# A change to a kernel

A Trainium2 kernel in Tile for eight cores. Each change is traced through the code before it is run; then its result is given, and at the end why.

## The inputs

From the reference program:

~~~python
D_MODEL = 1024
BATCH = 1
SEQ = 256
DEPTH = 1
SSM_EXPAND = 1
D_INNER = SSM_EXPAND * D_MODEL
SSM_HEAD_DIM = 64
SSM_HEADS = D_INNER // SSM_HEAD_DIM
SSM_GROUPS = 4
D_STATE = 128
CONV_K = 4
CONV_DIM = D_INNER + 2 * SSM_GROUPS * D_STATE
SSD_CHUNK = 128
DT_MIN = 1e-3
DT_MAX = 1e-1
NSA_HEAD_DIM = 64
NSA_HEADS = D_MODEL // NSA_HEAD_DIM
NSA_GROUPS = 4
NSA_REP = NSA_HEADS // NSA_GROUPS
NSA_WIDTH = NSA_HEADS * NSA_HEAD_DIM
NSA_KV_WIDTH = NSA_GROUPS * NSA_HEAD_DIM
CMP_BLOCK = 32
CMP_STRIDE = 16
CMP_HIDDEN = 2 * NSA_HEAD_DIM
SEL_BLOCK = 64
SEL_TOPN = 8
WINDOW = 256
Q_BLOCK = 64
N_EXPERTS = 32
TOP_K = 4
D_EXPERT = D_MODEL
SWIGLU_ALPHA = 1.702
SWIGLU_LIMIT = 7.0
NORM_EPS = 1e-5
IN_WIDTHS = (
    D_INNER,
    CONV_DIM,
    SSM_HEADS,
    NSA_WIDTH,
    NSA_KV_WIDTH, NSA_KV_WIDTH,
    NSA_KV_WIDTH, NSA_KV_WIDTH,
    NSA_KV_WIDTH, NSA_KV_WIDTH,
    3 * NSA_HEADS,
    2 * D_MODEL,
)
IN_DIM = int(sum(IN_WIDTHS))
~~~

The reference program's inputs, by name, type and shape, before any split over the cores:

~~~text
x: bfloat16 [1, 256, 1024]
mix_norm_w: bfloat16 [1, 1024]
w_in: bfloat16 [1, 1024, 7744]
conv_w: bfloat16 [1, 4, 2048]
conv_b: bfloat16 [1, 2048]
dt_bias: bfloat16 [1, 16]
a_log: bfloat16 [1, 16]
d_skip: bfloat16 [1, 16]
ssm_norm_w: bfloat16 [1, 1024]
cmp_pos_k: bfloat16 [1, 32, 64]
cmp_w1_k: bfloat16 [1, 2048, 128]
cmp_w2_k: bfloat16 [1, 128, 64]
cmp_pos_v: bfloat16 [1, 32, 64]
cmp_w1_v: bfloat16 [1, 2048, 128]
cmp_w2_v: bfloat16 [1, 128, 64]
w_branch_ssm: bfloat16 [1, 1024, 1024]
w_branch_nsa: bfloat16 [1, 1024, 1024]
w_out: bfloat16 [1, 1024, 1024]
ffn_norm_w: bfloat16 [1, 1024]
router_w: bfloat16 [1, 1024, 32]
router_b: bfloat16 [1, 32]
w_gate_up: bfloat16 [1, 32, 1024, 2048]
b_gate_up: bfloat16 [1, 32, 2048]
w_down: bfloat16 [1, 32, 1024, 1024]
b_down: bfloat16 [1, 32, 1024]
final_norm_w: bfloat16 [1024]
~~~

## The kernel

This version passes the check below. Parts that the changes do not touch are left out, as marked.

~~~python
from contextlib import ExitStack
from concourse import mybir
import concourse.bass as bass
AF = mybir.ActivationFunctionType
ALU = mybir.AluOpType
AX = mybir.AxisListType
BF = mybir.dt.bfloat16
F32 = mybir.dt.float32
G8 = [list(range(8))]
EPS = 1e-5
NEG = -1e30
CAP = 64
OVER = 192
PRE = (12, 2, 3)
NCH = 29
def input_shard_spec():
    return {}
def kernel(tc, ins, outs):
    nc = tc.nc
    V, S, T, GP, SY = nc.vector, nc.scalar, nc.tensor, nc.gpsimd, nc.sync
    pid = nc.partition_id()
    grp = pid // 2
    par = pid % 2
    ds = bass.ds
    def dep(a, b):
        tc.add_manual_dep(
            a.ins, b.ins.name,
            mybir.DependencyInfo(mybir.DependencyClass.Sync, mybir.DependencyReason.DATA),
            reason="prefetch depth",
        )
    def after(a, b):
        tc.add_manual_dep(
            a.ins, b.ins.name,
            mybir.DependencyInfo(mybir.DependencyClass.NoSync, mybir.DependencyReason.DATA),
            reason="engine order",
        )
    def bcast(cc, i, dst, src):
        inc = cc.remote_dma_broadcast_einops(dst, src, remote_sem=cc.sems[i], repeat="R p f -> S p R f")
        cc.wait_inc(cc.sems[i], inc, acquire=[dst])
    wp = tc.sbuf_pool(name="wch", bufs=NCH)
    sp = tc.sbuf_pool(name="perm", bufs=1)
    with wp as wpool, sp as pool, ExitStack() as mixst, ExitStack() as ccst:
        def tl(shape, dt, name):
            return pool.tile(shape, dt, name=name)
        ptl = tl
        biasw = tl([128, 2048], BF, "biasw")
        bdn = tl([128, 1024], BF, "bdn")
        x2sb = tl([128, 2, 128], F32, "x2sb")
        cols = tl([128, 64], F32, "cols")
        rows3 = tl([128, 384], BF, "rows3")
        nwrow, ffrow, fwrow = (rows3[:, 128 * i:128 * i + 128] for i in range(3))
        ident = tl([128, 128], BF, "ident")
        selE = tl([128, 4, CAP], BF, "selE")
        heT = tl([128, 8, 4 * CAP], BF, "heT")
        CT = tl([128, 4, 256], BF, "CT")
        clT = tl([128, 256], BF, "clT")
        x2af = tl([128, 8, 194], F32, "x2af")
        x2all = x2af[:].bitcast(BF)
        Gm = tl([128, 4, 2, CAP], BF, "Gm")
        Cb = tl([128, 2, 4, 2 * CAP], BF, "Cb")
        iota = tl([128, 2, CAP], BF, "iota")
        tpos = tl([128, 2, 4], F32, "tpos")
        r2 = tl([128, 2], F32, "r2")
        cl = tl([128, 2, 4], F32, "cl")
        clb = tl([128, 2, 4], BF, "clb")
        cnti = tl([128, 33], mybir.dt.int32, "cnti")
        msk = tl([128, 2, 32], BF, "msk")
        comb = tl([128, 2, 32], F32, "comb")
        ustr = tl([128, 128], BF, "ustr")
        onesb = tl([128, 128], BF, "onesb")
        zt2 = tl([128, 128], BF, "zt2")
        GP.memset(zt2[:], 0.0)
        mhalf = tl([128, 2], F32, "mhalf")
        GP.memset(mhalf[:], -0.5)
        mix = mixst.enter_context(tc.sbuf_pool(name="mix", bufs=1))
        def tl(shape, dt, name):
            return mix.tile(shape, dt, name=name)
        def tg(shape, dt, name, tag):
            return mix.tile(shape, dt, name=name, tag=tag)
        hist = []
        wgt = []
        def load(dst, src, gate=None):
            d = SY.dma_start(out=dst, in_=src)
            if gate is not None:
                dep(d, gate)
            n = len(hist)
            depth = 4 if n < 20 else 3
            if n >= depth:
                dep(d, hist[-depth])
            hist.append(d)
        def prefetch(count, gate=None):
            while count > 0 and len(wgt) < 48:
                e, m = divmod(len(wgt), 12)
                w = ins["w_gate_up"] if m < 8 else ins["w_down"]
                m %= 8
                src = w[0, ds(pid * 4 + e, 1), :, m * 256:(m + 1) * 256].rearrange("o (k p) c -> p (o k) c", p=128)
                if len(wgt) == 47:
                    t = [wpool.tile([128, 4, 256], BF, name="wchunk", tag="wchunk") for _ in range(2)]
                    for i in range(2):
                        load(t[i][:], src[:, 4 * i:4 * i + 4, :], gate)
                else:
                    t = wpool.tile([128, 8, 256], BF, name="wchunk", tag="wchunk")
                    load(t[:], src, gate)
                wgt.append(t)
                count -= 1
                gate = None
        def slot(shape):
            return wpool.tile(shape, BF, name="wchunk", tag="wchunk")
        w_in = ins["w_in"]
        def wcols(dst, off):
            load(dst, w_in[0, :, off].rearrange("(k p) c -> p k c", p=128))
        rowsA = tl([16, 128], BF, "rowsA")
        rowsB = tl([15, 128], BF, "rowsB")
        rowsC = tl([32, 128], BF, "rowsC")
        x_sb = tg([128, 2, 1024], BF, "x_sb", "tA")
        xv = ins["x"][0].rearrange("(a p) d -> a p d", p=128)
        SY.dma_start(out=x_sb[:, 0, :], in_=xv[0])
        S.dma_start(out=x_sb[:, 1, :], in_=xv[1])
        warm = tl([128, 2], F32, "warm")
        S.activation(warm[:], mhalf[:], AF.Square)
        S.dma_start(out=rowsA[0:8, :], in_=ins["mix_norm_w"][0].rearrange("(k p) -> k p", p=128))
        def conv_rows(i):
            o = (pid * 128, grp * 128 + 1024, grp * 128 + 1536)[i]
            SY.dma_start(out=rowsB[4 * i:4 + 4 * i, :], in_=ins["conv_w"][0, :, ds(o, 128)])
            SY.dma_start(out=rowsB[12 + i:13 + i, :], in_=ins["conv_b"][0:1, ds(o, 128)])
        rowsD = tl([128, 422], BF, "rowsD")
        V.memset(rowsD[:], 0.0)
        identf = tl([128, 128], F32, "identf")
        GP.memset(identf[:], 0.0)
        GP.affine_select(out=identf[:], in_=identf[:], compare_op=ALU.not_equal, fill=1.0, base=0,
                         pattern=[[-1, 128]], channel_multiplier=1)
        V.tensor_copy(ident[:], identf[:])
        wdg = tl([128, 8, 8], BF, "wdg")
        xBw = slot([128, 2, 8, 128])
        wxs, wB = xBw[:, 0], xBw[:, 1]
        Cqw = slot([128, 2, 8, 128])
        wC, wq = Cqw[:, 0], Cqw[:, 1]
        wtok = slot([128, 8, 256])
        kvw = slot([128, 2, 8, 128])
        wksw, wkvc = kvw[:, 0], kvw[:, 1]
        wmg = slot([128, 2, 8, 128])
        w1 = slot([128, 2, 8, 128])
        wb2 = slot([128, 2, 8, 128])
        wbs, wbn = wb2[:, 0], wb2[:, 1]
        wo = slot([128, 8, 128])
        w2k = tl([128, 128], BF, "w2k")
        w2v = tl([128, 64], BF, "w2v")
        KV = 4112
        wcols(wdg[:, :, 0:2], ds(pid * 2 + 3072, 2))
        wcols(wxs, ds(pid * 128 + 1024, 128))
        conv_rows(0)
        wcols(wB, ds(grp * 128 + 2048, 128))
        conv_rows(1)
        wcols(wC, ds(grp * 128 + 2560, 128))
        conv_rows(2)
        wcols(wtok[:, :, 128:256], ds(pid * 128, 128))
        wcols(wdg[:, :, 2:8], ds(pid * 6 + 5648, 6))
        wcols(wtok[:, :, 0:64], ds(grp * 64 + KV + 768, 64))
        wcols(wtok[:, :, 64:128], ds(grp * 64 + KV + 1280, 64))
        wcols(wq, ds(pid * 128 + 3088, 128))
        SY.dma_start(out=rowsA[8:16, :], in_=ins["ffn_norm_w"][0].rearrange("(k p) -> k p", p=128))
        wcols(wksw[:, :, 0:64], ds(grp * 64 + KV + 512, 64))
        wcols(wksw[:, :, 64:128], ds(grp * 64 + KV + 1024, 64))
        wcols(wkvc[:, :, 0:64], ds(grp * 64 + KV, 64))
        wcols(wkvc[:, :, 64:128], ds(grp * 64 + KV + 256, 64))
        SY.dma_start(out=rowsC[0:16, :], in_=ins["cmp_pos_k"][0].rearrange("(j r) d -> j (r d)", r=2))
        SY.dma_start(out=rowsC[16:32, :], in_=ins["cmp_pos_v"][0].rearrange("(j r) d -> j (r d)", r=2))
        wcols(wmg[:, 0], ds(pid * 128 + 5696, 128))
        wcols(wmg[:, 1], ds(pid * 128 + 6720, 128))
        SY.dma_start(out=w2k[:, 0:64], in_=ins["cmp_w2_k"][0])
        SY.dma_start(out=w2k[:, 64:128], in_=ins["cmp_w2_k"][0])
        SY.dma_start(out=w2v[:], in_=ins["cmp_w2_v"][0])
        for i, nm in enumerate(("cmp_w1_k", "cmp_w1_v")):
            load(w1[:, i], ins[nm][0, ds(par * 1024, 1024), :].rearrange("(j p) c -> p j c", p=128))
        for t_, nm in ((wbs, "w_branch_ssm"), (wbn, "w_branch_nsa")):
            load(t_, ins[nm][0, :, ds(pid * 128, 128)].rearrange("(k p) c -> p k c", p=128))
        load(wo[:], ins["w_out"][0, :, ds(pid * 128, 128)].rearrange("(k p) c -> p k c", p=128))
        prefetch(PRE[0])
        pp = tc.psum_pool(name="ps", bufs=1)
        ap_ = tc.sbuf_pool(name="tmp", bufs=2)
        with pp as psum, ap_ as tmp:
            def pj(shape, dt=F32):
                return psum.tile(shape, dt, name="pj", tag="pj", bufs=3)
            def ptr(shape, dt=BF):
                return psum.tile(shape, dt, name="ptr", tag="ptr", bufs=2)
            def pS(shape):
                return psum.tile(shape, F32, name="pS", tag="pS", bufs=2)
            ct = ptr([128, 8])
            T.transpose(ct[:], rowsA[0:8, :], ident[0:8, 0:8])
            V.tensor_copy(cols[:, 0:8], ct[:])
            ssx = tl([128, 2], F32, "ssx")
            junk = tl([128, 1024], BF, "junk")
            rx = tl([128, 2], F32, "rx")
            hs_ = tg([128, 2048], BF, "hs_", "tB")
            hT_ = tg([128, 2048], BF, "hT_", "tC")
            hs = hs_[:].rearrange("p (a d) -> p a d", a=2)
            hT = hT_[:].rearrange("p (k t) -> p k t", k=8)
            for a in range(2):
                S.activation(junk[:], x_sb[:, a, :], AF.Square, accum_out=ssx[:, a:a + 1])
                V.tensor_scalar(rx[:, a:a + 1], ssx[:, a:a + 1], 1.0 / 1024, EPS, ALU.mult, ALU.add)
                GP.tensor_tensor(rx[:, a:a + 1], rx[:, a:a + 1], mhalf[:, 0:1], ALU.pow)
                V.tensor_scalar(hs[:, a, :], x_sb[:, a, :], rx[:, a:a + 1], None, ALU.mult)
            for q in range(2):
                tp = ptr([128, 4, 256])
                for a in range(2):
                    for k in range(4):
                        kk = 4 * q + k
                        T.transpose(tp[:, k, a * 128:(a + 1) * 128], hs[:, a, kk * 128:(kk + 1) * 128], ident[:])
                for k in range(4):
                    kk = 4 * q + k
                    if k % 2 == 0:
                        V.tensor_scalar(hT[:, kk, :], tp[:, k, :], cols[:, kk:kk + 1], None, ALU.mult)
                    else:
                        S.activation(hT[:, kk, :], tp[:, k, :], AF.Copy, scale=cols[:, kk:kk + 1])
            ct = ptr([128, 32])
            T.transpose(ct[:, 16:31], rowsB[:], ident[0:15, 0:15])
            V.tensor_copy(cols[:, 16:31], ct[:, 16:31])
            T.transpose(ct[:, 0:16], rowsA[:], ident[0:16, 0:16])
            V.tensor_copy(cols[:, 8:16], ct[:, 8:16])
            for o, n, src in ((384, 2, ins["dt_bias"][0:1, ds(pid * 2, 2)]), (386, 2, ins["a_log"][0:1, ds(pid * 2, 2)]),
                              (388, 2, ins["d_skip"][0:1, ds(pid * 2, 2)]), (390, 32, ins["router_b"][0:1, :]),
                              (0, 128, ins["ssm_norm_w"][0:1, ds(pid * 128, 128)]),
                              (128, 128, ins["ffn_norm_w"][0:1, ds(pid * 128, 128)]),
                              (256, 128, ins["final_norm_w"][ds(pid * 128, 128)].rearrange("(o c) -> o c", o=1))):
                GP.dma_start(out=rowsD[0:1, o:o + n], in_=src)
            triu = tl([128, 128], F32, "triu")
            GP.memset(triu[:], 1.0)
            GP.affine_select(out=triu[:], in_=triu[:], compare_op=ALU.is_ge, fill=0.0, base=0,
                             pattern=[[1, 128]], channel_multiplier=-1)
            mk = tl([128, 3, 128], BF, "mk")
            V.memset(mk[:, 1, :], 0.25)
            V.tensor_scalar(mk[:, 0, :], triu[:], 0.25, None, ALU.mult)
            V.tensor_copy(mk[:, 2, :], mk[:, 0, :])
            V.tensor_sub(ustr[:], triu[:], identf[:])
            onesf = tl([128, 128], F32, "onesf")
            V.memset(onesf[:], 1.0)
            V.memset(onesb[:], 1.0)
            maskb = tl([128, 3, 128], BF, "maskb")
            GP.memset(maskb[:], 0.0)
            for i in (0, 2):
                GP.affine_select(out=maskb[:, i, :], in_=maskb[:, i, :], compare_op=ALU.is_ge, fill=NEG, base=0,
                                 pattern=[[-1, 128]], channel_multiplier=1)
            maskc = tl([128, 2, 16], BF, "maskc")
# ... lines 244 to 259 left out
            rw = tl([128, 32], BF, "rw")
            GP.dma_start(out=rw[:], in_=ins["router_w"][0, ds(pid * 128, 128), :])
            rwf = tl([128, 32], F32, "rwf")
            V.tensor_scalar(rwf[:], rw[:], ffnown[:], None, ALU.mult)
            xop = pj([128, 2, 128])
            for a in range(2):
                T.transpose(xop[:, a, :], xown[:, a, :], identf[:])
# ... lines 267 to 270 left out
            GP.memset(clT[:], 0.0)
            GP.dma_start(out=biasw[0:4, :], in_=ins["b_gate_up"][0, ds(pid * 4, 4), :])
            GP.dma_start(out=bdn[0:4, :], in_=ins["b_down"][0, ds(pid * 4, 4), :])
            GP.iota(iota[:], pattern=[[0, 2], [1, CAP]], base=0, channel_multiplier=0,
                    allow_small_or_imprecise_dtypes=True)
            GP.memset(selE[:], 0.0)
            GP.affine_select(out=selE[:], in_=selE[:], compare_op=ALU.not_equal, fill=1.0, base=0,
                             pattern=[[-1, 4], [0, CAP]], channel_multiplier=1)
            def chan(w):
                ps = pj([128, 256])
                for k in range(8):
                    T.matmul(ps[:], lhsT=w[:, k, :], rhs=hT[:, k, :], start=(k == 0), stop=(k == 7))
                return ps
            prow = pj([128, 422])
            T.matmul(prow[:], lhsT=onesb[:], rhs=rowsD[:], start=True, stop=True)
            V.tensor_copy(bcf[:], prow[:, 384:422])
# ... lines 287 to 290 left out
            z2 = tl([128, 2, 128], F32, "z2")
            pdg = pj([128, 2, 8])
            for a in range(2):
                for k in range(8):
                    T.matmul(pdg[:, a, :], lhsT=hT[:, k, a * 128:(a + 1) * 128], rhs=wdg[:, k, :],
                             start=(k == 0), stop=(k == 7))
            V.tensor_tensor(dtr[:], pdg[:, :, 0:2], bcf[:, 0:2].unsqueeze(1).to_broadcast([128, 2, 2]), ALU.add)
# ... lines 298 to 315 left out
            for i, w in enumerate((wxs, wB, wC)):
                ps = chan(w)
                u = tl([128, 256], F32, f"u{i}")
                cw = 16 + 4 * i
# ... lines 320 to 323 left out
                th = tmp.tile([128, 256], F32, name="thc")
                S.activation(th[:], u[:], AF.Tanh, scale=0.5)
                t = tl([128, 256], BF, f"xT{i}")
                V.scalar_tensor_tensor(t[:], th[:], 1.0, u[:], ALU.add, ALU.mult)
                xT.append(t)
            xsT, BT, CT_ = xT
            for a in range(2):
                ps = pj([128, 256])
                for k in range(8):
                    T.matmul(ps[:], lhsT=hT[:, k, a * 128:(a + 1) * 128], rhs=wtok[:, k, :],
                             start=(k == 0), stop=(k == 7))
                S.copy(vtok[:, a, :], ps[:, 0:128])
                th = tmp.tile([128, 128], F32, name="th")
                S.activation(th[:], ps[:, 128:256], AF.Tanh, scale=0.5)
                V.scalar_tensor_tensor(z2[:, a, :], th[:], 1.0, ps[:, 128:256], ALU.add, ALU.mult)
            pc = pj([128, 2, 2])
            T.matmul(pc[:, 0, :], lhsT=triu[:], rhs=adt[:, 0, :], start=True, stop=True)
            T.matmul(pc[:, 1, :], lhsT=triu[:], rhs=adt[:, 1, :], start=True, stop=False)
            T.matmul(pc[:, 1, :], lhsT=onesf[:], rhs=adt[:, 0, :], start=False, stop=True)
            csc = tl([128, 2, 2], F32, "csc")
            V.tensor_copy(csc[:], pc[:])
            adtb = tl([128, 2, 2, 128], F32, "adtb")
            V.tensor_copy(adtb[:], adt[:].unsqueeze(3).to_broadcast([128, 2, 2, 128]))
            sc = pj([128, 3, 128])
            T.matmul(sc[:, 0:2, :], lhsT=BT[:, 0:128], rhs=CT_[:, 0:256], start=True, stop=True)
            T.matmul(sc[:, 2, :], lhsT=BT[:, 128:256], rhs=CT_[:, 128:256], start=True, stop=True)
            CBm = tl([128, 3, 128], BF, "CBm")
            V.tensor_tensor(CBm[:], sc[:], mk[:], ALU.mult)
            tp = ptr([128, 2, 128])
            for a in range(2):
                T.transpose(tp[:, a, :], xsT[:, a * 128:(a + 1) * 128], ident[:])
            xst = tl([128, 2, 128], BF, "xst")
            V.tensor_copy(xst[:], tp[:])
            xc = tl([128, 2, 128], BF, "xc")
            for a in range(2):
                for h in range(2):
                    V.tensor_scalar(xc[:, a, h * 64:h * 64 + 64], xst[:, a, h * 64:h * 64 + 64],
                                    dt[:, a, h:h + 1], 0.5, ALU.mult, ALU.mult)
            Ms = []
            for h in range(2):
                pb = pj([128, 256])
                T.matmul(pb[:, 0:128], lhsT=adtb[:, 0, h, :], rhs=triu[:], start=True, stop=True)
                T.matmul(pb[:, 128:256], lhsT=adtb[:, 0, h, :], rhs=onesf[:], start=True, stop=False)
                T.matmul(pb[:, 128:256], lhsT=adtb[:, 1, h, :], rhs=triu[:], start=False, stop=True)
                dd = tmp.tile([128, 3, 128], F32, name="dd")
                V.tensor_scalar(dd[:, 0:2, :].rearrange("p a b -> p (a b)"), pb[:], csc[:, 0, h:h + 1], 0.0,
                                ALU.subtract, ALU.min)
                V.tensor_scalar(dd[:, 2, :], pb[:, 128:256], csc[:, 1, h:h + 1], 0.0, ALU.subtract, ALU.min)
                de = tmp.tile([128, 3, 128], BF, name="de")
                S.activation(de[:], dd[:], AF.Exp)
                M = tl([128, 3, 128], BF, f"M{h}")
                V.tensor_tensor(M[:], de[:], CBm[:], ALU.mult)
                Ms.append(M)
            yp = pj([128, 2, 128])
            for h in range(2):
                c0, c1 = h * 64, h * 64 + 64
                T.matmul(yp[:, 0, c0:c1], lhsT=Ms[h][:, 0, :], rhs=xc[:, 0, c0:c1], start=True, stop=True)
                T.matmul(yp[:, 1, c0:c1], lhsT=Ms[h][:, 1, :], rhs=xc[:, 0, c0:c1], start=True, stop=False)
                T.matmul(yp[:, 1, c0:c1], lhsT=Ms[h][:, 2, :], rhs=xc[:, 1, c0:c1], start=False, stop=True)
            dsk = tl([128, 2], F32, "dsk")
            V.tensor_scalar(dsk[:], bcf[:, 4:6], 0.5, None, ALU.mult)
            yy = tl([128, 2, 128], F32, "yy")
            for h in range(2):
                c0, c1 = h * 64, h * 64 + 64
                V.scalar_tensor_tensor(yy[:, :, c0:c1], xst[:, :, c0:c1], dsk[:, h:h + 1], yp[:, :, c0:c1],
                                       ALU.mult, ALU.add)
            V.tensor_tensor(yy[:], yy[:], z2[:], ALU.mult)
            ssq = tl([128, 2], F32, "ssq")
            for a in range(2):
                S.activation(junk[:, 0:128], yy[:, a, :], AF.Square, scale=0.5, accum_out=ssq[:, a:a + 1])
            yy2 = tl([128, 2, 128], F32, "yy2")
            GP.tensor_tensor(yy2[:], yy[:], nwrow.unsqueeze(1).to_broadcast([128, 2, 128]), ALU.mult)
            ssall = tl([128, 8, 2], F32, "ssall")
            hall = tl([128, 8, 32], F32, "hall")
            cs = ccst.enter_context(tc.collective(replica_groups=G8, shared_outs=[ssall[:], hall[:]], sems=2))
            bcast(cs, 0, ssall[:], ssq[:])
            ps = chan(wq)
            S.copy(qTz[0:64, 0, :], ps[0:64, :])
            S.copy(qTz[64:128, 1, :], ps[64:128, :])
            kT = []
            ps = chan(wksw)
            for i in range(2):
                t = tl([128, 256], BF, f"kT{i}")
                V.tensor_copy(t[0:64, :], ps[64 * i:64 * i + 64, :])
                S.copy(t[64:128, :], ps[64 * i:64 * i + 64, :])
                kT.append(t)
            kcT = []
            ps = chan(wkvc)
            for i in range(2):
                t = tl([128, 240], BF, f"kc{i}")
                V.tensor_copy(t[0:64, 0:239], ps[64 * i:64 * i + 64, ds(par * 16, 239)])
                V.tensor_copy(t[64:128, 0:239], ps[64 * i:64 * i + 64, ds(par * 16 + 1, 239)])
                kcT.append(t)
            mg = []
            for i in range(2):
                ps = chan(wmg[:, i])
                t = tl([128, 256], F32, f"mg{i}")
                S.activation(t[:], ps[:], AF.Tanh, scale=0.5)
                mg.append(t)
            posT = tl([128, 2, 8], BF, "posT")
            ct = ptr([128, 32])
            T.transpose(ct[:], rowsC[:], ident[0:32, 0:32])
            for i in range(2):
                V.tensor_copy(posT[:, i, :], ct[:, ds(par * 8 + 16 * i, 8)])
            hp = pj([128, 2, 16])
            for i in range(2):
                for j in range(8):
                    T.matmul(hp[:, i, 0:15], lhsT=w1[:, i, j, :], rhs=kcT[i][:, 2 * j:2 * j + 225:16],
                             start=(j == 0), stop=(j == 7))
                for j in range(8):
                    T.matmul(hp[:, i, 15:16], lhsT=w1[:, i, j, :], rhs=posT[:, i, j:j + 1],
                             start=(j == 0), stop=(j == 7))
            hps = tl([128, 32], F32, "hps")
            hpb = tl([128, 2], F32, "hpb")
            GP.memset(hps[:], 0.0)
            V.tensor_copy(hpb[:].unsqueeze(2), hp[:, :, 15:16])
            V.tensor_tensor(hps[:].rearrange("p (i n) -> p i n", i=2)[:, :, 0:15], hp[:, :, 0:15],
                            hpb[:].unsqueeze(2).to_broadcast([128, 2, 15]), ALU.add)
            bcast(cs, 1, hall[:], hps[:])
            ccst.close()
            uu = tl([128, 2, 16], F32, "uu")
            hv = hall[:].rearrange("p r (i n) -> p r i n", i=2)
            V.tensor_tensor(uu[:].unsqueeze(1), hv[:, ds(grp * 2, 1)], hv[:, ds(grp * 2 + 1, 1)], ALU.add)
            u2 = tl([128, 2, 16], F32, "u2")
            V.tensor_tensor(u2[:], uu[:], uu[:], ALU.mult)
            V.scalar_tensor_tensor(u2[:], u2[:], 1.0 / 0.044715, uu[:], ALU.add, ALU.mult)
            S.activation(u2[:], u2[:], AF.Tanh, scale=0.7978845608028654 * 0.044715)
            gl = tl([128, 2, 16], BF, "gl")
            V.scalar_tensor_tensor(gl[:], u2[:], 1.0, uu[:], ALU.add, ALU.mult)
            pk = pj([128, 128])
            T.matmul(pk[:, 0:16], lhsT=w2k[:], rhs=gl[:, 0, :],
                     start=True, stop=True)
            T.matmul(pk[0:16, 64:128], lhsT=gl[:, 1, :], rhs=w2v[:], start=True, stop=True)
            kcc = tl([128, 16], BF, "kcc")
            V.tensor_scalar(kcc[:], pk[:, 0:16], 0.5, None, ALU.mult)
            vc = tl([128, 64], BF, "vc")
            V.memset(vc[:], 0.0)
            V.tensor_scalar(vc[0:16, :], pk[0:16, 64:128], 0.5, None, ALU.mult)
            op = psum.tile([128, 2, 128], F32, name="op", tag="op")
            T.matmul(op[:].rearrange("p a d -> p (a d)"), lhsT=zt[:, 0:128], rhs=zt[:], start=True, stop=False)
            def attn(b):
                for h in range(2):
                    sps = pS([128, 3, 128])
                    T.matmul(sps[:].rearrange("p a d -> p (a d)"), lhsT=ident[:],
                             rhs=maskb[:].rearrange("p a d -> p (a d)"), start=True, stop=False)
                    T.matmul(sps[:, 0, :], lhsT=qTz[:, h, 0:128], rhs=kT[b][:, 0:128], start=False, stop=False)
                    T.matmul(sps[:, 1:3, :], lhsT=qTz[:, h, 128:256], rhs=kT[b][:, 0:256], start=False, stop=True)
                    m3 = tmp.tile([128, 3], F32, name="m3")
                    V.tensor_reduce(m3[:], sps[:], AX.X, ALU.max)
                    V.tensor_tensor(m3[:, 1:2], m3[:, 1:2], m3[:, 2:3], ALU.max)
                    nm = tmp.tile([128, 2], F32, name="nm")
                    V.tensor_scalar(nm[:], m3[:, 0:2], -0.125, None, ALU.mult)
                    P = tmp.tile([128, 3, 128], BF, name="P")
                    den = tmp.tile([128, 2], F32, name="den")
                    S.activation(P[:, 0, :], sps[:, 0, :], AF.Exp, bias=nm[:, 0:1], scale=0.125,
                                 accum_out=den[:, 0:1])
                    S.activation(P[:, 1:3, :], sps[:, 1:3, :], AF.Exp, bias=nm[:, 1:2], scale=0.125,
                                 accum_out=den[:, 1:2])
                    rd = tmp.tile([128, 2], F32, name="rd")
                    V.reciprocal(rd[:], den[:])
                    V.tensor_tensor(rd[:], rd[:], gat[:, :, 3 * h + 1 + b], ALU.mult)
                    V.tensor_scalar(P[:, 0, :], P[:, 0, :], rd[:, 0:1], None, ALU.mult)
                    V.tensor_scalar(P[:, 1:3, :], P[:, 1:3, :], rd[:, 1:2], None, ALU.mult)
                    tp = ptr([128, 3, 128])
                    for i in range(3):
                        T.transpose(tp[:, i, :], P[:, i, :], ident[:])
                    PT = tmp.tile([128, 3, 128], BF, name="PT")
                    V.tensor_copy(PT[:], tp[:])
                    c0, c1 = h * 64, h * 64 + 64
                    v0, v1 = b * 64, b * 64 + 64
                    T.matmul(op[:, 0, c0:c1], lhsT=PT[:, 0, :], rhs=vtok[:, 0, v0:v1], start=False, stop=False)
                    T.matmul(op[:, 1, c0:c1], lhsT=PT[:, 1, :], rhs=vtok[:, 0, v0:v1], start=False, stop=False)
                    T.matmul(op[:, 1, c0:c1], lhsT=PT[:, 2, :], rhs=vtok[:, 1, v0:v1], start=False, stop=False)
            attn(0)
            rs = tl([128, 2], F32, "rs")
            GP.tensor_tensor(rs[:].unsqueeze(1), ssall[:, ds(grp * 2, 1), :], ssall[:, ds(grp * 2 + 1, 1), :], ALU.add)
            GP.tensor_scalar(rs[:], rs[:], 4.0 / 256, 4.0 * EPS, ALU.mult, ALU.add)
            GP.tensor_tensor(rs[:], rs[:], mhalf[:], ALU.pow)
            yn = tl([128, 2, 128], BF, "yn")
            ysS = tl([128, 256], BF, "ysS")
            tp = ptr([128, 2, 128])
            for a in range(2):
                GP.tensor_scalar(yn[:, a, :], yy2[:, a, :], rs[:, a:a + 1], None, ALU.mult)
                T.transpose(tp[:, a, :], yn[:, a, :], ident[:])
            S.copy(ysS[:].rearrange("p (a t) -> p a t", a=2), tp[:])
            yaS = tg([128, 8, 256], BF, "yaS", "tB")
# ... lines 510 to 514 left out
            attn(1)
            sps = pj([128, 2, 2, 16])
            for h in range(2):
                T.matmul(sps[:, h], lhsT=ident[:], rhs=maskc[:], start=True, stop=False)
                for lt in range(2):
                    T.matmul(sps[:, h, lt, :], lhsT=qTz[:, h, lt * 128:lt * 128 + 128], rhs=kcc[:],
# ... lines 521 to 531 left out
            V.tensor_tensor(Pc[:], sd[:], d2[:].unsqueeze(3).to_broadcast([128, 2, 2, 16]), ALU.mult)
            pct = ptr([16, 4, 128])
            for h in range(2):
                for lt in range(2):
                    T.transpose(pct[:, 2 * h + lt, :], Pc[:, h, lt, :], ident[:])
            V.tensor_copy(PcT[0:16], pct[:])
            for h in range(2):
# ... lines 539 to 542 left out
            S.copy(on[:], op[:])
            tp = ptr([128, 2, 128])
            ysN = tl([128, 256], BF, "ysN")
            for a in range(2):
                T.transpose(tp[:, a, :], on[:, a, :], ident[:])
            g = V.tensor_copy(ysN[:].rearrange("p (a t) -> p a t", a=2), tp[:])
            prefetch(PRE[1], g)
            bcast(cc, 1, yaN[:], ysN[:])
            mt = []
            for i, (w, ya) in enumerate(((wbs, yaS), (wbn, yaN))):
                ps = pj([128, 256])
                for k in range(8):
                    T.matmul(ps[:], lhsT=w[:, k, :], rhs=ya[:, k, :], start=(k == 0), stop=(k == 7))
                t = tl([128, 256], F32, f"mt{i}")
                V.scalar_tensor_tensor(t[:], mg[i][:], 1.0, ps[:], ALU.add, ALU.mult)
                mt.append(t)
            msend = tl([128, 256], BF, "msend")
            g = V.tensor_tensor(msend[:], mt[0][:], mt[1][:], ALU.add)
            prefetch(PRE[2], g)
            bcast(cc, 2, mall[:], msend[:])
            pT = pj([128, 256])
            for k in range(8):
                T.matmul(pT[:], lhsT=wo[:, k, :], rhs=mall[:, k, :], start=(k == 0), stop=(k == 7))
            ps = pj([128, 2, 128])
            for a in range(2):
                for k in range(8):
# ... lines 569 to 571 left out
            V.scalar_tensor_tensor(x2T[:], pT[:], 0.5, xoT[:], ALU.mult, ALU.add)
            pl = pj([128, 2, 32])
            for a in range(2):
                T.matmul(pl[:, a, :], lhsT=x2T[:, a * 128:(a + 1) * 128], rhs=rwf[:], start=True, stop=True)
# ... lines 576 to 599 left out
            V.tensor_copy(ml[:], msk[:, :, ds(pid * 4, 4)])
            po = pj([128, 2, 4])
            T.matmul(po[:, 0, :], lhsT=ustr[:], rhs=ml[:, 0, :], start=True, stop=True)
            T.matmul(po[:, 1, :], lhsT=ustr[:], rhs=ml[:, 1, :], start=True, stop=False)
# ... lines 604 to 606 left out
            def pick(e, ps):
                for a in range(2):
                    V.tensor_scalar(Gm[:, e, a, :], iota[:, 0, :], tpos[:, a, e:e + 1], r2[:, a:a + 1],
                                    ALU.is_equal, ALU.mult)
                for k in range(8):
                    for a in range(2):
                        T.matmul(ps[:, k, :], lhsT=x2all[:, k, a * 194:a * 194 + 128], rhs=Gm[:, e, a, :],
                                 start=(a == 0), stop=(a == 1))
                V.tensor_copy(heT[:, 0:4, e * CAP:(e + 1) * CAP], ps[:, 0:4, :])
                S.copy(heT[:, 4:8, e * CAP:(e + 1) * CAP], ps[:, 4:8, :])
            pick(0, pj([128, 8, CAP]))
            pcn = pj([128, 32])
            for a in range(2):
                T.matmul(pcn[:], lhsT=onesb[:], rhs=msk[:, a, :], start=(a == 0), stop=(a == 1))
# ... lines 621 to 637 left out
        def tl(shape, dt, name):
            return moe.tile(shape, dt, name=name)
# ... lines 640 to 647 left out
        with mp as psum, tp2 as tmp, tc.sbuf_pool(name="fb", bufs=1, reuse_waits="tile") as fb:
            accs = [psum.tile([128, 2, 256], F32, name=f"acc{c}", tag=f"acc{c}") for c in range(4)]
            cc = ccst.enter_context(tc.collective(replica_groups=G8, shared_outs=[recv[:], xaf[:]], sems=2))
            def overflow():
                it = fb.tile([128, OVER], F32, name="fit")
                GP.iota(it[:], pattern=[[1, OVER]], base=CAP, channel_multiplier=0,
                        allow_small_or_imprecise_dtypes=True)
                pos = psum.tile([128, 2, 32], F32, name="fpos", tag="gps")
# ... lines 656 to 658 left out
                tpa = fb.tile([128, 2, 32], F32, name="ftpa")
# ... lines 660 to 662 left out
                ones = fb.tile([1, OVER], BF, name="fones")
# ... lines 664 to 668 left out
            def spill(e, it, tpa, ones):
                te = fb.tile([128, 2, 2], F32, name="fte")
                V.tensor_copy(te[:, 0, :].unsqueeze(2), tpa[:, :, ds(e, 1)])
                V.tensor_copy(te[:, 1, :].unsqueeze(2), comb[:, :, ds(e, 1)])
                bg = fb.tile([1, 2048], BF, name="fbg")
                SY.dma_start(out=bg[:], in_=ins["b_gate_up"][0, ds(e, 1), :])
                wd = fb.tile([128, 8, 128], BF, name="fwd")
                SY.dma_start(out=wd[:], in_=ins["w_down"][0, ds(e, 1), :, ds(pid * 128, 128)].rearrange(
                    "o (k p) c -> p (o k) c", p=128))
                G2 = fb.tile([128, 2, OVER], BF, name="fG")
                C2 = fb.tile([128, 2, OVER], BF, name="fC")
# ... lines 680 to 682 left out
                CA = fb.tile([128, 2, 128], BF, name="fCA")
                CB = fb.tile([64, 2, 128], BF, name="fCB")
                tp = psum.tile([128, 2, 2, 128], BF, name="ftp", tag="ups")
                for a in range(2):
                    T.transpose(tp[:, 0, a, :], C2[:, a, 0:128], ident[:])
                    T.transpose(tp[0:64, 1, a, :], C2[:, a, 128:OVER], ident[:])
                V.tensor_copy(CA[:], tp[:, 0])
                V.tensor_copy(CB[:], tp[0:64, 1])
                h2 = fb.tile([128, 8, OVER], BF, name="fh")
                for k in range(8):
                    ps = psum.tile([128, OVER], F32, name="fps", tag="yps", bufs=2)
# ... lines 694 to 697 left out
                a2 = fb.tile([128, 8, OVER], BF, name="fa")
                for m in range(8):
                    wf = fb.tile([128, 8, 256], BF, name="fw", bufs=2)
                    SY.dma_start(out=wf[:], in_=ins["w_gate_up"][0, ds(e, 1), :, m * 256:(m + 1) * 256].rearrange(
                        "o (k p) c -> p (o k) c", p=128))
                    pss = []
                    for odd in range(2):
                        ps = psum.tile([128, OVER], F32, name="fgu", tag=("gps", "ups")[odd])
                        T.matmul(ps[:], lhsT=bg[:, 256 * m + odd:256 * m + 256:2], rhs=ones[:], start=True, stop=False)
                        for k in range(8):
                            T.matmul(ps[:], lhsT=wf[:, k, odd:256:2], rhs=h2[:, k, :], start=False, stop=(k == 7))
                        pss.append(ps)
                    glu = fb.tile([128, OVER], BF, name="fglu")
                    V.tensor_scalar(glu[:], pss[0][:], 7.0, None, ALU.min)
                    th = fb.tile([128, OVER], BF, name="fth")
                    S.activation(th[:], glu[:], AF.Tanh, scale=0.851)
                    upc = fb.tile([128, OVER], BF, name="fup")
# ... lines 715 to 718 left out
                for n, (lo, hi) in enumerate(((0, 128), (128, OVER))):
                    yp2 = psum.tile([hi - lo, 128], F32, name="fy", tag="yps", bufs=2)
                    for m in range(8):
                        T.matmul(yp2[:], lhsT=a2[:, m, lo:hi], rhs=wd[:, m, :], start=(m == 0), stop=(m == 7))
                    y = fb.tile([hi - lo, 128], BF, name=f"fys{n}")
                    V.tensor_copy(y[:], yp2[:])
                    ys.append(y)
                px = psum.tile([128, 2, 128], F32, name="fx", tag="gps")
                for a in range(2):
# ... lines 728 to 730 left out
            def wdc(t, m):
                return t[m // 4][:, m % 4, :] if isinstance(t, list) else t[:, m, :]
            for e in range(4):
                w = wgt[12 * e:12 * e + 12]
                gps = psum.tile([128, 8, CAP], F32, name="gps", tag="gps")
                ups = psum.tile([128, 8, CAP], F32, name="ups", tag="ups")
                aT = tmp.tile([128, 8, CAP], BF, name="aT")
                for m in range(8):
                    for par, dst in ((0, gps), (1, ups)):
                        T.matmul(dst[:, m, :], lhsT=biasw[:, 256 * m + par:256 * m + 256:2], rhs=selE[:, e, :],
                                 start=True, stop=False)
                        for k in range(8):
                            T.matmul(dst[:, m, :], lhsT=w[m][:, k, par:256:2], rhs=heT[:, k, e * CAP:(e + 1) * CAP],
                                     start=False, stop=(k == 7))
                    if m % 4 == 3:
                        q = slice(m - 3, m + 1)
                        glu = tmp.tile([128, 4, CAP], BF, name="glu")
                        V.tensor_scalar(glu[:], gps[:, q, :], 7.0, None, ALU.min)
                        th = tmp.tile([128, 4, CAP], BF, name="thm")
                        S.activation(th[:], glu[:], AF.Tanh, scale=0.851)
                        upc = tmp.tile([128, 4, CAP], BF, name="upc")
# ... lines 752 to 757 left out
                tp = psum.tile([128, 2, 128], BF, name="cbp", tag="yps", bufs=2)
                for a in range(2):
                    T.transpose(tp[:, a, :], Cb[:, a, e, :], ident[:])
                S.copy(CT[:, e, :].rearrange("p (a t) -> p a t", a=2), tp[:])
                if e < 3:
                    pick(e + 1, psum.tile([128, 8, CAP], F32, name="pk", tag="yps", bufs=2))
                if e == 0:
                    tp = psum.tile([4, 2, 128], BF, name="clp", tag="gps")
                    for a in range(2):
                        T.transpose(tp[:, a, :], clb[:, a, :], ident[:])
                    S.copy(clT[0:4, :].rearrange("p (a t) -> p a t", a=2), tp[:])
                    for c in range(4):
# ... lines 770 to 774 left out
                for c in range(4):
                    yps = psum.tile([128, 256], F32, name="yps", tag="yps", bufs=2)
# ... lines 777 to 780 left out
                    ysb = tmp.tile([128, 256], BF, name="ysb")
# ... lines 782 to 806 left out
            fp = psum.tile([128, 128], F32, name="fp", tag="gps")
            for k in range(8):
                T.matmul(fp[:], lhsT=ident[:], rhs=recv[:, k, 0, :], start=(k == 0), stop=(k == 7))
            fd = tl([128, 128], F32, "fd")
            V.tensor_reduce(fd[:], recv[:, :, 1, :].rearrange("p r f -> p f r"), AX.X, ALU.add)
# ... lines 812 to 826 left out
            for a in range(2):
                for i in range(2):
                    r = slice(4 * i, 4 * i + 4)
                    V.tensor_scalar(ob[:, a, r], xall[:, r, a * 130:a * 130 + 128], fs[:, a:a + 1], None, ALU.mult)
                    q = SY if i == 0 else S
                    q.dma_start(out=od[a][:, 512 * i:512 * i + 512], in_=ob[:, a, r].rearrange("p r c -> p (r c)"))
~~~

## The check

Each version is built for the chip and then run in the instruction-level simulator with its race detector on. The run must end, and the outputs must be finite and agree with the reference within bounds. A version can fail by a data race, a semaphore race, a deadlock, NaN or inf, wrong values, a read of memory that it has not written, or a refusal by the build. The simulator fills memory that was never written with NaN and refuses most reads of bytes that still belong to an earlier tile. Tile gives a tile its slot at its first write; tiles of one tag take their slots in the order in which the code first writes them, while other ready work may be reordered; a deadlock over slots is found when the kernel is built.

## Change 1, to the kernel above

~~~diff
--- before.py
+++ after.py
@@ -111,7 +111,7 @@
             load(dst, w_in[0, :, off].rearrange("(k p) c -> p k c", p=128))
         rowsA = tl([16, 128], BF, "rowsA")
         rowsB = tl([15, 128], BF, "rowsB")
-        rowsC = tl([32, 128], BF, "rowsC")
+        rowsC = tl([16, 256], BF, "rowsC")
         x_sb = tg([128, 2, 1024], BF, "x_sb", "tA")
         xv = ins["x"][0].rearrange("(a p) d -> a p d", p=128)
         SY.dma_start(out=x_sb[:, 0, :], in_=xv[0])
@@ -139,7 +139,7 @@
         kvw = slot([128, 2, 8, 128])
         wksw, wkvc = kvw[:, 0], kvw[:, 1]
         wmg = slot([128, 2, 8, 128])
-        w1 = slot([128, 2, 8, 128])
+        w1 = slot([128, 2, 4, 256])
         wb2 = slot([128, 2, 8, 128])
         wbs, wbn = wb2[:, 0], wb2[:, 1]
         wo = slot([128, 8, 128])
@@ -163,15 +163,15 @@
         wcols(wksw[:, :, 64:128], ds(grp * 64 + KV + 1024, 64))
         wcols(wkvc[:, :, 0:64], ds(grp * 64 + KV, 64))
         wcols(wkvc[:, :, 64:128], ds(grp * 64 + KV + 256, 64))
-        SY.dma_start(out=rowsC[0:16, :], in_=ins["cmp_pos_k"][0].rearrange("(j r) d -> j (r d)", r=2))
-        SY.dma_start(out=rowsC[16:32, :], in_=ins["cmp_pos_v"][0].rearrange("(j r) d -> j (r d)", r=2))
+        SY.dma_start(out=rowsC[0:8, :], in_=ins["cmp_pos_k"][0].rearrange("(j r) d -> j (r d)", r=4))
+        SY.dma_start(out=rowsC[8:16, :], in_=ins["cmp_pos_v"][0].rearrange("(j r) d -> j (r d)", r=4))
         wcols(wmg[:, 0], ds(pid * 128 + 5696, 128))
         wcols(wmg[:, 1], ds(pid * 128 + 6720, 128))
         SY.dma_start(out=w2k[:, 0:64], in_=ins["cmp_w2_k"][0])
-        SY.dma_start(out=w2k[:, 64:128], in_=ins["cmp_w2_k"][0])
         SY.dma_start(out=w2v[:], in_=ins["cmp_w2_v"][0])
         for i, nm in enumerate(("cmp_w1_k", "cmp_w1_v")):
-            load(w1[:, i], ins[nm][0, ds(par * 1024, 1024), :].rearrange("(j p) c -> p j c", p=128))
+            load(w1[:, i], ins[nm][0, ds(par * 1024, 1024), :].rearrange(
+                "(j p s) c -> p j (s c)", p=128, s=2))
         for t_, nm in ((wbs, "w_branch_ssm"), (wbn, "w_branch_nsa")):
             load(t_, ins[nm][0, :, ds(pid * 128, 128)].rearrange("(k p) c -> p k c", p=128))
         load(wo[:], ins["w_out"][0, :, ds(pid * 128, 128)].rearrange("(k p) c -> p k c", p=128))
@@ -407,32 +407,39 @@
                 V.tensor_copy(t[0:64, :], ps[64 * i:64 * i + 64, :])
                 S.copy(t[64:128, :], ps[64 * i:64 * i + 64, :])
                 kT.append(t)
-            kcT = []
-            ps = chan(wkvc)
+            ps = pj([128, 256])
+            for k in range(8):
+                T.matmul(ps[:], lhsT=wkvc[:, k, :].rearrange("p (i d s) -> p i s d", i=2, s=2), rhs=hT[:, k, :],
+                         start=(k == 0), stop=(k == 7))
+            kvb = tl([128, 240], BF, "kvb")
+            V.tensor_copy(kvb[:], ps[:, ds(par * 16, 240)])
+            kcT = [tl([128, 2, 240], BF, f"kc{i}") for i in range(2)]
             for i in range(2):
-                t = tl([128, 240], BF, f"kc{i}")
-                V.tensor_copy(t[0:64, 0:239], ps[64 * i:64 * i + 64, ds(par * 16, 239)])
-                V.tensor_copy(t[64:128, 0:239], ps[64 * i:64 * i + 64, ds(par * 16 + 1, 239)])
-                kcT.append(t)
+                for s_ in range(2):
+                    for r in range(4):
+                        c0 = 64 * i + 32 * s_
+                        V.tensor_copy(kcT[i][32 * r:32 * r + 32, s_, 0:237], kvb[c0:c0 + 32, r:r + 237])
             mg = []
             for i in range(2):
                 ps = chan(wmg[:, i])
                 t = tl([128, 256], F32, f"mg{i}")
                 S.activation(t[:], ps[:], AF.Tanh, scale=0.5)
                 mg.append(t)
-            posT = tl([128, 2, 8], BF, "posT")
-            ct = ptr([128, 32])
-            T.transpose(ct[:], rowsC[:], ident[0:32, 0:32])
+            posT = tl([128, 2, 2, 4], BF, "posT")
+            ct = ptr([128, 2, 16])
+            for s_ in range(2):
+                T.transpose(ct[:, s_, :], rowsC[:, s_:256:2], ident[0:16, 0:16])
             for i in range(2):
-                V.tensor_copy(posT[:, i, :], ct[:, ds(par * 8 + 16 * i, 8)])
+                V.tensor_copy(posT[:, i], ct[:, :, ds(par * 4 + 8 * i, 4)])
+            GP.tensor_copy(w2k[:, 64:128], w2k[:, 0:64])
             hp = pj([128, 2, 16])
             for i in range(2):
-                for j in range(8):
-                    T.matmul(hp[:, i, 0:15], lhsT=w1[:, i, j, :], rhs=kcT[i][:, 2 * j:2 * j + 225:16],
-                             start=(j == 0), stop=(j == 7))
-                for j in range(8):
-                    T.matmul(hp[:, i, 15:16], lhsT=w1[:, i, j, :], rhs=posT[:, i, j:j + 1],
-                             start=(j == 0), stop=(j == 7))
+                for n, rhs in ((slice(0, 15), lambda j, o: kcT[i][:, o, 4 * j:4 * j + 225:16]),
+                               (slice(15, 16), lambda j, o: posT[:, i, o, j:j + 1])):
+                    for j in range(4):
+                        for o in range(2):
+                            T.matmul(hp[:, i, n], lhsT=w1[:, i, j, 128 * o:128 * o + 128], rhs=rhs(j, o),
+                                     start=(j + o == 0), stop=(j + o == 4))
             hps = tl([128, 32], F32, "hps")
             hpb = tl([128, 2], F32, "hpb")
             GP.memset(hps[:], 0.0)
~~~

### Trace

1. Diff, in order.
 - `rowsC`: [16, 256] instead of [32, 128], pool `mix`.
 - `w1`: slot view [128, 2, 4, 256], tag `wchunk`.
 - `rowsC` DMAs: four tokens per row, to partitions 0:8 and 8:16.
 - The second `w2k` DMA is removed.
 - `w1` loads: rows split `(j p s)`, with s joined to c.
 - `chan(wkvc)` is written out with permuted weight columns; PSUM tag `pj`.
 - New `kvb` [128, 240]; `kcT` becomes two [128, 2, 240] tiles, filled by 16 VectorE copies.
 - `posT` is [128, 2, 2, 4]; `ct` is [128, 2, 16], tag `ptr`, with two transposes.
 - `GP.tensor_copy(w2k[:, 64:128], w2k[:, 0:64])`.
 - The `hp` matmul loops are rewritten with j in 0..3 and o in 0..1.

2. The w1 slot. Old bytes per partition: 2·8·128·2 = 4096. New: 2·4·256·2 = 4096. The number of `slot` calls and the order of the first writes are unchanged, so the order in which the `wchunk` tiles take their slots is unchanged. The source `(j p s) c -> p j (s c)` covers 4·128·2 = 1024 rows, and c is `CMP_HIDDEN` = 128. The s stride is one row of 128, so `(s c)` is a contiguous run of 256 and matches `w1[:, i]` as [128, 4, 256]. The two loads still call `load`, so the `hist` depth chain keeps its count.

3. Which weight row does a cell hold? `w1[p, i, j, 128*o + c]` is row par·1024 + 256j + 2p + o. With 64 values per token, that is token 4j + p//32 in the half block and feature 2·(p mod 32) + o. The right operand must therefore carry, at partition 32r + d and plane o, token offset r and feature 2d + o.

4. The projection. `wkvc[:, k, :].rearrange("p (i d s) -> p i s d", i=2, s=2)` gives free dims of count 2, 2, 32 with steps 64, 1, 2. Output partition 64i + 32s + d comes from column 64i + 2d + s. Columns 0:64 of `wkvc` are the key and 64:128 the value, so i is right and the feature is 2d + s. M is 128, matching `ps` [128, 256].
 Is the operand legal? Partitions still come from dim 0 with a plain step, and the later dims are element steps along the partition, which is the form the Trainium skill's SBUF page requires. It describes operands as start plus step and count pairs in a 4-D layout; one partition dim and three free dims fit. The Trainium skill does not say that weights must have a single free dim. Nothing printed refuses it, though a builder restriction on the stationary operand cannot be excluded.

5. `kvb`. `ps[:, ds(par * 16, 240)]` reaches column 239 for par 0 and 255 for par 1, inside 256. VectorE reads fp32 PSUM and writes bf16 SBUF. All 240 columns of all 128 partitions are written.

6. The copies. For i, s_, r: source `kvb[c0:c0 + 32, r:r + 237]` with c0 = 64i + 32s_.
 - First (0,0,0): partitions 0:32, columns 0:237, to `kcT[0][0:32, 0, 0:237]`.
 - Middle (0,1,2): partitions 32:64, columns 2:239, to partitions 64:96 in plane 1.
 - Last (1,1,3): partitions 96:128, columns 3:240, to `kcT[1][96:128, 1, 0:237]`.
 Every block starts on a 32 boundary and holds 32 partitions. Column 240 is the exclusive bound of `kvb`, so there is no overrun. Each copy has one SBUF input, so the hang of two SBUF inputs in different quadrants does not arise. Source and destination are distinct tiles, so overlap under a two-port mode does not arise. Odd r changes only 4-byte alignment, and bf16 may start at any 2-byte multiple.

7. The windows. `kcT[i][:, o, 4 * j:4 * j + 225:16]` gives 15 columns. At j = 0 the columns are 0, 16, …, 224; at j = 3 they are 12, …, 236. The last written column is 236, so the unwritten 237..239 are never read. Column 16n + 4j at partition 32r + d holds token par·16 + 16n + 4j + r and feature 2d + o, as step 3 requires.

8. The position rows. `cmp_pos_k[0]` is [32, 64]; with r=4 it becomes [8, 256], which fits `rowsC[0:8, :]`, and the value rows fill 8:16. All 16 partitions are written before the transpose. `rowsC[:, s_:256:2]` is [16, 128]; element p is 2p + s_ = 64r + 2d + s_, so p = 32r + d. The identity is 16×16 and the output [128, 16] in bf16. Each output run is 16 elements and starts at byte 0 or 32, so pairs are aligned words, which the Trainium skill's PSUM page asks of a transpose with 2-byte output. The second transpose clears bits, not data, so the first 16 columns survive.
 `ct[:, :, ds(par * 4 + 8 * i, 4)]` ends at 4 + 8 + 4 = 16 at most. Half block par begins at token 16·par, which is row 4·par. `posT[:, i]` is [128, 2, 4], the same shape.

9. The accumulation flags. Does `j + o` mark more than one start or stop? Sums for j 0..3 and o 0..1 are 0,1 / 1,2 / 2,3 / 3,4. Only (0,0) gives 0 and only (3,1) gives 4. So each group has one start, first, and one stop, last. Groups run one after another: columns 0:15 finish eight matmuls before column 15:16 starts, for i = 0 and then i = 1. A start clears the bank's bits when no other group in `hp` is open, and completed data remains. The lambdas capture `i`, `kcT` and `posT`, but are called inside the same trip of i, so late binding does no harm. `hp[:, i, n]` receives [128, 15] and [128, 1], matching the operands.

10. `w2k`. The first half comes from the remaining DMA; the second from a GpSimd copy, SBUF to SBUF. Tile sees the read of 0:64 and the write of 64:128, and the matmul `lhsT=w2k[:]` comes later in the code, so it waits for both. No partition crosses a Q7 core. The copy waits only for a SyncE DMA whose loads depend on earlier loads, not on GpSimd, so no cycle forms. The removed DMA was not appended to `hist`, so no explicit dependency named it.

11. Tags. `pj` gets one tile where `chan(wkvc)` took one, released by the `kvb` copy alone. `ptr` has one `ct` as before, 64 bytes in a bank. Names `kvb`, `kc0`, `kc1` are written before they are read, and pool `mix` has `bufs=1` with distinct names. The collectives and their semaphores are not touched; `hps` keeps its columns, 0:15 filled and 15 left from the memset.

12. Space per partition: `rowsC` +256, `kvb` +480, the two `kc` tiles +960, together 1696 bytes plus padding. `wch` alone is 29·4096 = 118784, and several tiles of `mix` lie in left-out lines, so the total cannot be formed. The growth is small, but it is the one item that the printed lines leave open.

13. Weighing. The riskiest new access is the shifted read `kvb[c0:c0 + 32, r:r + 237]` paired with the stepped window; `V.tensor_copy(kvb[:], ps[:, ds(par * 16, 240)])` and the bound 236 close it. Row, feature and position orders agree between weights, tokens and positions. Residual risks are SBUF space and acceptance of the multi-dim stationary operand, both refusals by the build. The forecast is a pass.

Verdict before the run: it passes the check (chance of passing: 82 in 100).

### Result

The version was refused by the build.

~~~text
AssertionError: matmul: the stationary operand (lhsT) lowers to [[2048, 128], [64, 2], [1, 2], [2, 32]], which must be a [K, M] pattern with exactly one free dimension (got 4 dims including the partition dim); slice or rearrange lhsT so its free dims merge (the compiler back end: "RHS AP can only have one free dimension")
~~~

## Trying a fix

The message gives the lowering of `lhsT`: 128 partitions, then three free dims, [64, 2], [1, 2] and [2, 32]. They come from `rearrange("p (i d s) -> p i s d", i=2, s=2)` on `wkvc[:, k, :]`: i steps 64, s steps 1, d steps 2. Since 64 and 1 and 2 cannot merge in that order, four dims remain where one partition and one free dim are allowed. Change 1's written-out projection set this off. The repair can hold the same column order contiguously in SBUF. `wksw` has finished its printed use once `chan(wksw)` has run, so four strided VectorE copies can place the order there without another tile. The other printed `lhsT` operands, `w1` slices included, have one free dim.

~~~diff
--- before.py
+++ after.py
@@ -408,8 +408,9 @@
                 S.copy(t[64:128, :], ps[64 * i:64 * i + 64, :])
                 kT.append(t)
-            ps = pj([128, 256])
-            for k in range(8):
-                T.matmul(ps[:], lhsT=wkvc[:, k, :].rearrange("p (i d s) -> p i s d", i=2, s=2), rhs=hT[:, k, :],
-                         start=(k == 0), stop=(k == 7))
+            for i in range(2):
+                for s_ in range(2):
+                    c0 = 64 * i + 32 * s_
+                    V.tensor_copy(wksw[:, :, c0:c0 + 32], wkvc[:, :, 64 * i + s_:64 * i + 64:2])
+            ps = chan(wksw)
             kvb = tl([128, 240], BF, "kvb")
             V.tensor_copy(kvb[:], ps[:, ds(par * 16, 240)])
~~~

Each copy moves [128, 8, 32], and the four fill columns 0:128 in the order i, s, d. `chan(wksw)` then reads one contiguous free dim. Tile orders the copies after the first `chan(wksw)` and before the second. The slot count is unchanged and no space is added by this patch. What remains is a left-out later use of `wksw`, and the space of change 1's larger tiles, which the first refusal may have hidden. A pass is likely. Chance of passing: 82 in 100.

The patched version passed the check.

The run confirms the patched version for the check only, as it was not run on a chip. The patch cures the fault: the permuted order is kept and only the operand's layout changes. It gives up an overlap: the copies overwrite `wksw`, so they wait for the first `chan(wksw)`, and the second projection waits for them. The run also settles the space that the forecast left open. No other printed `lhsT` needs mending.

## Why change 1 failed

The deciding rule, exactly one free dimension for the stationary operand, comes from the message. With the counts of this operand, two neighbouring dims merge only if the outer step equals the inner step times the inner count, and neither pair of this operand does. Before the change, `chan(wkvc)` passed `w[:, k, :]`, whose single contiguous free dim met the rule.

On a chip. The build refuses this version, so no program exists and nothing reaches a chip.

The trace in hindsight. Step 4 went wrong. It found the pattern correctly, then closed legality with "one partition dim and three free dims fit", taking a general 4-D operand layout as permission for the stationary operand. "Nothing printed refuses it" closed the step on the absence of a rule, although it named the very restriction as possible. Step 12 then called SBUF space the one item that the printed lines leave open, although step 4 had left this operand open too. Step 13 ranked the shifted read of `kvb` as the riskiest new access, repeated the operand as a residual risk and still forecast a pass.

The printed code gave a warning: every other printed `lhsT` has one free dim, as in `w[:, k, :]`, `wf[:, k, odd:256:2]` and `x2all[:, k, a * 194:a * 194 + 128]`, and the new operand is the only one whose dims do not merge.

The recounts of the window bound 236, the `posT` slice ending at 16, and the start and stop sums in steps 7 to 9 hold, and the patched version keeps those lines. The 1696 bytes of growth in step 12 hold too, and the patch adds no tile.

To carry over. When a change slices or rearranges `lhsT`, write out step and count of each free dim and test whether they merge into one. If they do not, the build refuses a plain matmul (one without `perf_mode=DoubleRow`); lay the order out in SBUF beforehand, as the patch does, or use operands that each have one free dim.
